# A change to a kernel

A Trainium2 kernel in Tile for eight cores. Each change is traced through the code before it is run; then its result is given, and at the end why.

## The inputs

From the reference program:

~~~python
D_MODEL = 1024
BATCH = 1
SEQ = 1024
DEPTH = 2
N_META = 16
CHUNK = 64
Q_BLOCK = 128
MIX_WIDTH = D_MODEL
LRU_WIDTH = MIX_WIDTH // 2
LRU_BLOCKS = 8
LRU_BLOCK_DIM = LRU_WIDTH // LRU_BLOCKS
LRU_CONV = 4
LRU_C = 8.0
ATT_WIDTH = MIX_WIDTH - LRU_WIDTH
DIFF_HEADS = 4
DIFF_HEAD_DIM = ATT_WIDTH // (2 * DIFF_HEADS)
V_HEAD_DIM = 2 * DIFF_HEAD_DIM
ROPE_THETA = 10000.0
D_FF = 3 * D_MODEL
FFN_CONV = 3
NORM_EPS = 1e-6
SUBLN_EPS = 1e-5
IN_WIDTH = 2 * LRU_WIDTH + 3 * ATT_WIDTH
NEG_INF = -1e30
kernel_name = "hymba_rglru_diffattn_convffn"
_drawn_inputs = setup_float32
def setup_float32(seed: int = 0) -> dict:
    key = jax.random.key(0)
    ks = jax.random.split(key, 26)
    f32 = jnp.float32
    L = DEPTH
    def nrm(k, shape, scale):
        return jax.random.normal(k, shape, f32) * scale
    def gain(k, shape):
        return 1.0 + 0.02 * jax.random.normal(k, shape, f32)
    u = jax.random.uniform(ks[13], (L, LRU_WIDTH), f32, 0.9, 0.999)
    s = u ** (1.0 / LRU_C)
    a_param = jnp.log(s) - jnp.log1p(-s)
    return {
        "x": nrm(ks[0], (BATCH, SEQ, D_MODEL), 1.0),
        "meta_tokens": nrm(ks[1], (N_META, D_MODEL), 1.0),
        "ln_mix_pre": gain(ks[2], (L, D_MODEL)),
        "ln_mix_post": gain(ks[3], (L, D_MODEL)),
        "ln_ffn_pre": gain(ks[4], (L, D_MODEL)),
        "ln_ffn_post": gain(ks[5], (L, D_MODEL)),
        "w_in": nrm(ks[6], (L, D_MODEL, IN_WIDTH), D_MODEL ** -0.5),
        "lru_conv_w": nrm(ks[7], (L, LRU_CONV, LRU_WIDTH), LRU_CONV ** -0.5),
        "lru_conv_b": nrm(ks[8], (L, LRU_WIDTH), 0.01),
        "lru_wa": nrm(ks[9], (L, LRU_BLOCKS, LRU_BLOCK_DIM, LRU_BLOCK_DIM), LRU_BLOCK_DIM ** -0.5),
        "lru_ba": nrm(ks[10], (L, LRU_BLOCKS, LRU_BLOCK_DIM), 0.01),
        "lru_wx": nrm(ks[11], (L, LRU_BLOCKS, LRU_BLOCK_DIM, LRU_BLOCK_DIM), LRU_BLOCK_DIM ** -0.5),
        "lru_bx": nrm(ks[12], (L, LRU_BLOCKS, LRU_BLOCK_DIM), 0.01),
        "lru_a_param": a_param,
        "lru_out_norm": gain(ks[14], (L, LRU_WIDTH)),
        "lam_q1": nrm(ks[15], (L, DIFF_HEAD_DIM), 0.1),
        "lam_k1": nrm(ks[16], (L, DIFF_HEAD_DIM), 0.1),
        "lam_q2": nrm(ks[17], (L, DIFF_HEAD_DIM), 0.1),
        "lam_k2": nrm(ks[18], (L, DIFF_HEAD_DIM), 0.1),
        "diff_subln": gain(ks[19], (L, V_HEAD_DIM)),
        "w_out": nrm(ks[20], (L, MIX_WIDTH, D_MODEL), MIX_WIDTH ** -0.5),
        "w_up": nrm(ks[21], (L, D_MODEL, 2 * D_FF), D_MODEL ** -0.5),
        "ffn_conv_w": nrm(ks[22], (L, FFN_CONV, D_FF), FFN_CONV ** -0.5),
        "ffn_conv_b": nrm(ks[23], (L, D_FF), 0.01),
        "w_down": nrm(ks[24], (L, D_FF, D_MODEL), D_FF ** -0.5),
    }
def setup_float32(seed=0):
    import zlib
    import numpy as np
    out = dict(_drawn_inputs(seed))
    spreads = {}
    factors = {'ln_ffn_post': 3.368,
     'lru_ba': 28.223,
     'lru_bx': 8.0,
     'lru_out_norm': 10.381,
     'lam_q2': 2.746,
     'diff_subln': 13.201,
     'ffn_conv_b': 6.987}
    for name, (base, spread) in spreads.items():
        noise = np.random.default_rng([zlib.crc32(name.encode()), seed]).standard_normal(out[name].shape)
        drawn = base * np.exp(spread * noise) if base else spread * noise
        out[name] = __import__('jax').numpy.asarray(drawn.astype(out[name].dtype))
    for name, factor in factors.items():
        out[name] = (out[name] * factor).astype(out[name].dtype)
    return out
def setup_inputs():
    return {k: jnp.asarray(v).astype(jnp.bfloat16) for k, v in setup_float32(0).items()}
~~~

## The kernel

This version passes the check below.

~~~python
import math
import ml_dtypes
import numpy as np
import concourse.bass as bass
from concourse import mybir
from concourse.expressions import smax
BF = mybir.dt.bfloat16
F32 = mybir.dt.float32
ACT = mybir.ActivationFunctionType
OP = mybir.AluOpType
AX = mybir.AxisListType
G = [list(range(8))]
D = 1024
NMETA = 16
TT = 1040
NS = (66, 64)
T0 = (0, 528)
TS = (528, 512)
NPB = ml_dtypes.bfloat16
def input_shard_spec():
    c8 = ("core_a", "core_b", "hbm")
    return {
        "lru_conv_w": (None, None, c8),
        "lru_conv_b": (None, c8),
        "lru_wa": (None, c8, None, None),
        "lru_ba": (None, c8, None),
        "lru_wx": (None, c8, None, None),
        "lru_bx": (None, c8, None),
        "lru_a_param": (None, c8),
        "ffn_conv_w": (None, None, c8),
        "ffn_conv_b": (None, c8),
    }
def _tables():
    ident = np.eye(128, dtype=np.float32)
    perm = np.zeros((128, 128), np.float32)
    for b in range(0, 128, 64):
        for i in range(32):
            perm[b + 32 + i, b + i] = 1.0
            perm[b + i, b + 32 + i] = 1.0
    inv = (1.0 / (10000.0 ** (np.arange(0, 64, 2, dtype=np.float32) / 64.0))).astype(np.float32)
    ang = np.arange(TT, dtype=np.float32)[None, :] * inv[:, None]
    c, s = np.cos(ang), np.sin(ang)
    cos = np.concatenate([c * 0.125, c * 0.125, c, c], 0)
    sin = np.concatenate([-s * 0.125, s * 0.125, -s, s], 0)
    qrow = np.zeros((9, TT), np.float32)
    krow = np.zeros((9, TT), np.float32)
    for i in range(8):
        b = NMETA + 128 * i
        qrow[i, b:b + 64] = 1.0
        krow[i, b + 64:b + 128] = -1e30
    krow[8, :] = 1.0
    sel = np.zeros((8, 82, 66), np.float32)
    for r in range(8):
        for f in range(66):
            if r == 0:
                sel[r, (66 + f) if f < 16 else f - 16, f] = 1.0
            else:
                sel[r, f, f] = 1.0
    t = lambda a: a.astype(NPB)
    return t(ident), t(perm), t(cos), t(sin), t(qrow), t(krow), t(sel)
def kernel(tc, ins, outs):
    nc = tc.nc
    V, S, PE, SP, PL = nc.vector, nc.scalar, nc.tensor, nc.sync, nc.gpsimd
    mult, add, sub, mx_ = OP.mult, OP.add, OP.subtract, OP.max
    ident_d, perm_d, cos_d, sin_d, qrow_d, krow_d, sel_d = [
        nc.inline_tensor(a, name=n) for a, n in zip(_tables(), ("t_id", "t_pm", "t_cos", "t_sin", "t_qr", "t_kr", "t_sel"))
    ]
    pid = SP.partition_id()
    pools = [
        tc.sbuf_pool(name="cst", bufs=1), tc.sbuf_pool(name="wts", bufs=1), tc.sbuf_pool(name="act", bufs=1),
        tc.psum_pool(name="big", bufs=2), tc.psum_pool(name="att", bufs=2), tc.psum_pool(name="acc", bufs=1),
    ]
    from contextlib import ExitStack
    with ExitStack() as st:
        cst, wts, sb, pbig, patt, pacc = [st.enter_context(p) for p in pools]
        def big(name="big"):
            return pbig.tile([128, 2, 512], F32, name="big", tag="big")
        def att(name="att"):
            return patt.tile([128, 512], F32, name="att", tag="att")
        ordered = mybir.DependencyInfo(mybir.DependencyClass.NoSync, mybir.DependencyReason.SCHED_ONLY)
        table = {"load": S.preload_act_table_set("natural_log_exp_and_others"), "base": [], "gelu": []}
        def base_act(out, in_, func, **kw):
            if table["gelu"]:
                ld = S.preload_act_table_set("natural_log_exp_and_others")
                for g in table["gelu"]:
                    tc.add_manual_dep(ld.ins, g.ins.name, ordered, reason="table order")
                table["load"], table["gelu"] = ld, []
            i = S.activation(out, in_, func, **kw)
            if table["load"] is not None:
                tc.add_manual_dep(i.ins, table["load"].ins.name, ordered, reason="table order")
            table["base"].append(i)
            return i
        def gelu_act(out, in_):
            i = S.activation(out, in_, ACT.Gelu_apprx_tanh)
            for b in table["base"]:
                tc.add_manual_dep(i.ins, b.ins.name, ordered, reason="table order")
            if not table["gelu"]:
                table["last"], table["base"] = table["base"], []
            else:
                for b in table["last"]:
                    tc.add_manual_dep(i.ins, b.ins.name, ordered, reason="table order")
            table["gelu"].append(i)
            return i
        xa = sb.tile([82, D], BF, name="xa", tag="xa")
        xb = sb.tile([64, D], BF, name="xb", tag="xb")
        sel = cst.tile([82, 66], BF, name="sel")
        ident = cst.tile([128, 128], BF, name="ident")
        SP.dma_start(out=xa[0:66, :], in_=ins["x"][0, bass.ds(smax(pid * 66 - 16, 0), 66), :])
        SP.dma_start(out=sel[:], in_=sel_d[bass.ds(pid, 1)].rearrange("o r f -> (o r) f"))
        S.dma_start(out=xa[66:82, :], in_=ins["meta_tokens"][:, :])
        S.dma_start(out=ident[:], in_=ident_d[:])
        SP.dma_start(out=xb[:], in_=ins["x"][0, bass.ds(pid * 64 + 512, 64), :])
        r128 = cst.tile([90, 128], BF, name="r128")
        r64 = cst.tile([40, 64], BF, name="r64")
        for i, n in enumerate(("ln_mix_pre", "ln_mix_post", "ln_ffn_pre", "ln_ffn_post")):
            S.dma_start(out=r128[16 * i:16 * i + 16], in_=ins[n].rearrange("l (k p) -> (l k) p", p=128))
        wi = [wts.tile([128, 8, 384], BF, name=f"wi{l}") for l in range(2)]
        wo = [wts.tile([128, 8, D], BF, name=f"wo{l}", tag="wo") for l in range(1)]
        wu = [wts.tile([128, 8, 768], BF, name=f"wu{l}", tag="wu") for l in range(1)]
        wd = [wts.tile([128, 24, D], BF, name=f"wd{l}", tag="wd") for l in range(1)]
        wo.append(wo[0]); wu.append(wu[0]); wd.append(wd[0])
        def load_wi(l, j):
            W = ins["w_in"][l].rearrange("(k p) c -> p k c", p=128)
            if j < 4:
                SPd = SP.dma_start(out=wi[l][:, :, j * 64:(j + 1) * 64], in_=W[:, :, bass.ds(pid * 64 + 512 * j, 64)])
            else:
                SPd = SP.dma_start(out=wi[l][:, :, 256:384], in_=W[:, :, bass.ds((pid // 2) * 128 + 2048, 128)])
            return SPd
        def load_wo(l, k):
            return SP.dma_start(out=wo[l][:, k], in_=ins["w_out"][l][k * 128:(k + 1) * 128, :])
        def load_wu(l, j):
            sec, kk = j // 4, j % 4
            W = ins["w_up"][l].rearrange("(k p) c -> p k c", p=128)
            return SP.dma_start(out=wu[l][:, 2 * kk:2 * kk + 2, sec * 384:(sec + 1) * 384],
                                in_=W[:, 2 * kk:2 * kk + 2, bass.ds(pid * 384 + 3072 * sec, 384)])
        def load_wd(l, k):
            return SP.dma_start(out=wd[l][:, k], in_=ins["w_down"][l][k * 128:(k + 1) * 128, :])
        for j in range(5):
            load_wi(0, j)
        pend = []
        for l in range(2):
            if l:
                pend += [(load_wi, l, j) for j in range(5)]
            pend += [(load_wo, l, k) for k in range(8)] + [(load_wu, l, j) for j in range(8)] + [(load_wd, l, k) for k in range(24)]
        def pump(n, on):
            for _ in range(n):
                if pend:
                    f, l, j = pend.pop(0)
                    d = f(l, j)
                    if on is not None:
                        tc.add_manual_dep(d.ins, on.ins.name, mybir.DependencyInfo(mybir.DependencyClass.Sync, mybir.DependencyReason.DATA), reason="pace")
        perm = cst.tile([128, 128], BF, name="perm")
        cos = cst.tile([128, TT], BF, name="cos")
        sin = cst.tile([128, TT], BF, name="sin")
        S.dma_start(out=perm[:], in_=perm_d[:])
        S.dma_start(out=cos[:], in_=cos_d[:])
        S.dma_start(out=sin[:], in_=sin_d[:])
        qT = cst.tile([128, TT], BF, name="qT")
        kT = cst.tile([128, TT], BF, name="kT")
        S.dma_start(out=qT[64:73], in_=qrow_d[:])
        S.dma_start(out=kT[64:73], in_=krow_d[:])
        SP.dma_start(out=r128[64:82], in_=ins["ffn_conv_w"].rearrange("l k (j p) -> (l k j) p", p=128))
        SP.dma_start(out=r128[82:88], in_=ins["ffn_conv_b"].rearrange("l (j p) -> (l j) p", p=128))
        SP.dma_start(out=r128[88:90], in_=ins["diff_subln"][:, :])
        SP.dma_start(out=r64[0:8, :], in_=ins["lru_conv_w"].rearrange("l k c -> (l k) c"))
        SP.dma_start(out=r64[8:10, :], in_=ins["lru_conv_b"][:, :])
        SP.dma_start(out=r64[10:12, :], in_=ins["lru_ba"].rearrange("l o c -> (l o) c"))
        SP.dma_start(out=r64[12:14, :], in_=ins["lru_bx"].rearrange("l o c -> (l o) c"))
        SP.dma_start(out=r64[14:16, :], in_=ins["lru_a_param"][:, :])
        for i, n in enumerate(("lam_q1", "lam_k1", "lam_q2", "lam_k2")):
            SP.dma_start(out=r64[16 + 2 * i:18 + 2 * i, :], in_=ins[n][:, :])
        SP.dma_start(out=r64[24:40, :], in_=ins["lru_out_norm"].rearrange("l (r c) -> (l r) c", c=64))
        wg = cst.tile([64, 2, 128], BF, name="wg")
        SP.dma_start(out=wg[:, :, 0:64], in_=ins["lru_wa"].rearrange("l o c d -> c (l o) d"))
        SP.dma_start(out=wg[:, :, 64:128], in_=ins["lru_wx"].rearrange("l o c d -> c (l o) d"))
        ones = cst.tile([128, 128], BF, name="ones")
        onesD = cst.tile([128, 128], BF, name="onesD")
        ones512 = cst.tile([128, 128], BF, name="ones512")
        ones128 = cst.tile([128, 128], BF, name="ones128")
        onesf = cst.tile([64, 128], F32, name="onesf")
        eps6 = cst.tile([128, 1], F32, name="eps6")
        eps5 = cst.tile([128, 1], F32, name="eps5")
        one_e = cst.tile([128, 1], F32, name="one_e")
        V.memset(onesD[:], 1.0 / 1024)
        V.memset(eps6[:], 1e-6)
        V.memset(ones[:], 1.0)
        V.memset(ones512[:], 1.0 / 512)
        V.memset(ones128[:], 1.0 / 128)
        V.memset(onesf[:], 1.0)
        V.memset(eps5[:], 1e-5)
        V.memset(one_e[:], 1.0 + 2.0 ** -23)
        vt = cst.tile([128, 9, 128], BF, name="vt")
        pTm = cst.tile([128, 512], BF, name="pTm")
        pTmm = cst.tile([128, 16], BF, name="pTmm")
        xr2 = cst.tile([128, TT + 8], BF, name="xr2")
        mixo = [cst.tile([128, 2, TS[s]], BF, name=f"mixo{s}") for s in range(2)]
        V.memset(vt[:, 0, :], 0.0)
        V.memset(pTm[:], 0.0)
        V.memset(pTmm[:], 0.0)
        V.memset(xr2[:, 0:4], 0.0)
        for s in range(2):
            V.memset(mixo[s][64:128, 1, :], 0.0)
        h = [cst.tile([128, 8, NS[s]], F32, name=f"h{s}") for s in range(2)]
        U = [cst.tile([128, 8, TS[s]], BF, name=f"U{s}") for s in range(2)]
        pc = cst.tile([128, 90], F32, name="pc")
        pc64 = cst.tile([128, 40], F32, name="pc64")
        tp = patt.tile([128, 90], BF, name="tp", tag="att")
        PE.transpose(tp[:, 0:90], r128[:], ident[0:90, 0:90])
        V.tensor_copy(pc[:], tp[:, 0:90])
        def gcol(kind, l):
            c = 16 * kind + 8 * l
            return pc[:, c:c + 8]
        def bc(ap, n):
            return ap.unsqueeze(2).broadcast_to((ap.shape[0], ap.shape[1], n))
        def params():
            tp2 = patt.tile([128, 40], BF, name="tp2", tag="att")
            PE.transpose(tp2[0:64, 0:40], r64[:], ident[0:40, 0:40])
            V.tensor_copy(pc64[0:64], tp2[0:64, 0:40])
            V.tensor_copy(pc64[64:128], tp2[0:64, 0:40])
            r = {}
            for l in range(2):
                for j in range(2):
                    t = cst.tile([128, 128], BF, name=f"cw{l}{j}")
                    for half in range(2):
                        tap = (3, 2, 1, 0)[2 * j + half]
                        for cc in range(2):
                            rows = slice(64 * half, 64 * half + 64)
                            V.tensor_scalar(out=t[rows, 64 * cc:64 * cc + 64], in0=ident[rows, 64 * half:64 * half + 64],
                                            scalar1=pc64[rows, 4 * l + tap:4 * l + tap + 1], scalar2=None, op0=mult)
                    r["cw", l, j] = t
            gb = cst.tile([128, 2], F32, name="gb")
            V.tensor_copy(gb[0:64, :], pc64[0:64, 10:12])
            V.tensor_copy(gb[64:128, :], pc64[64:128, 12:14])
            r["gb"] = gb
            ab = cst.tile([64, 2], F32, name="ab")
            V.scalar_tensor_tensor(out=ab[:], in0=pc64[0:64, 14:16], scalar=-1.0, in1=pc64[0:64, 14:16], op0=mult, op1=mx_)
            base_act(ab[:], ab[:], ACT.Exp, scale=-1.0)
            base_act(ab[:], ab[:], ACT.Ln, bias=1.0)
            am = cst.tile([64, 2], F32, name="am")
            V.tensor_scalar(out=am[:], in0=pc64[0:64, 14:16], scalar1=0.0, scalar2=None, op0=OP.min)
            V.tensor_tensor(out=am[:], in0=am[:], in1=ab[:], op=sub)
            ls8 = cst.tile([64, 2], F32, name="ls8")
            ls16 = cst.tile([64, 2], F32, name="ls16")
            V.tensor_scalar(out=ls8[:], in0=am[:], scalar1=8.0, scalar2=None, op0=mult)
            V.tensor_scalar(out=ls16[:], in0=am[:], scalar1=16.0, scalar2=None, op0=mult)
            r["ls8"], r["ls16"] = ls8, ls16
            pr = cst.tile([64, 4], F32, name="pr")
            V.tensor_tensor(out=pr[:, 0:2], in0=pc64[0:64, 16:18], in1=pc64[0:64, 18:20], op=mult)
            V.tensor_tensor(out=pr[:, 2:4], in0=pc64[0:64, 20:22], in1=pc64[0:64, 22:24], op=mult)
            lp = att()
            PE.matmul(lp[:, 0:4], onesf[:], pr[:], start=True, stop=True)
            le = cst.tile([128, 4], F32, name="le")
            base_act(le[:], lp[:, 0:4], ACT.Exp)
            nl = cst.tile([128, 2], F32, name="nl")
            V.tensor_tensor(out=nl[:], in0=le[:, 2:4], in1=le[:, 0:2], op=sub)
            sg = cst.tile([128, 2], F32, name="sg")
            for l in range(2):
                li = 0.8 - 0.6 * math.exp(-0.3 * l)
                V.tensor_scalar(out=nl[:, l:l + 1], in0=nl[:, l:l + 1], scalar1=-li, scalar2=None, op0=add)
                V.tensor_scalar(out=sg[:, l:l + 1], in0=pc[:, 88 + l:89 + l], scalar1=1.0 - li, scalar2=None, op0=mult)
            r["nl"], r["sg"] = nl, sg
            return r
        def gather(s, out, src, pat):
            with tc.collective(replica_groups=G, shared_outs=[out], sems=1, stream=f"s{s}") as cc:
                (recv,) = cc.sems
                inc = cc.remote_dma_broadcast_einops(out, src, remote_sem=recv, repeat=pat)
                cc.wait_inc(recv, inc, acquire=[out])
                return cc.last_trigger
        def alltoall(s, out, src, pat):
            with tc.collective(replica_groups=G, shared_outs=[out], sems=1, stream=f"s{s}") as cc:
                (recv,) = cc.sems
                inc = cc.remote_dma_broadcast_einops(out, src, remote_sem=recv, rearrange=pat)
                cc.wait_inc(recv, inc, acquire=[out])
                return cc.last_trigger
        def rstd_of(sq, n, s, epst=None):
            ps = att()
            for k in range(8):
                mm = PE.matmul(ps[:, :n], onesD[:], sq[:, k, :], start=(k == 0), stop=(k == 7))
            rs = sb.tile([128, n], F32, name="rs", tag=f"rs{s}")
            base_act(rs[:], ps[:, :n], ACT.Ln, bias=eps6[:])
            base_act(rs[:], rs[:], ACT.Exp, scale=-0.5)
            return rs
        def pre_norm(l, s, kind):
            n = NS[s]
            sq = sb.tile([128, 8, n], BF, name="sq", tag=f"sq{s}")
            S.activation(sq[:], h[s][:], ACT.Square)
            hg = sb.tile([128, 8, n], F32, name="hg", tag=f"hg{s}")
            V.tensor_tensor(out=hg[:], in0=h[s][:], in1=bc(gcol(kind, l), n), op=mult)
            rs = rstd_of(sq, n, s)
            u = sb.tile([128, 8, n], BF, name="u", tag=f"u{s}")
            V.tensor_tensor(out=u[:], in0=hg[:], in1=rs[:].unsqueeze(1).broadcast_to((128, 8, n)), op=mult)
            return gather(s, U[s][:].rearrange("p k (r f) -> p k r f", r=8), u[:], "R p k f -> S p k R f")
        def post_norm(l, s, kind, y):
            n = NS[s]
            yv = y[:, :, 0:4 * n].rearrange("p b (m f) -> p b m f", m=4)
            sq = sb.tile([128, 8, n], BF, name="sq", tag=f"sq{s}")
            S.activation(sq[:].rearrange("p (b m) f -> p b (m f)", b=2), y[:, :, 0:4 * n], ACT.Square)
            yg = sb.tile([128, 8, n], F32, name="hg", tag=f"hg{s}")
            for b in range(2):
                V.tensor_tensor(out=yg[:, 4 * b:4 * b + 4], in0=yv[:, b], in1=bc(gcol(kind, l)[:, 4 * b:4 * b + 4], n), op=mult)
            rs = rstd_of(sq, n, s)
            V.tensor_tensor(out=yg[:], in0=yg[:], in1=rs[:].unsqueeze(1).broadcast_to((128, 8, n)), op=mult)
            V.tensor_tensor(out=h[s][:], in0=h[s][:], in1=yg[:], op=add)
        def proj(l, s, m, ps):
            n4 = TS[s] // 2
            last = None
            for c in range(2):
                for k in range(8):
                    last = PE.matmul(ps[:, c, :n4], wi[l][:, k, 128 * m:128 * m + 128], U[s][:, k, c * n4:(c + 1) * n4],
                                     start=(k == 0), stop=(k == 7))
            return last
        def halves(t, s):
            return t.rearrange("p (c f) -> p c f", c=2)
        def stage_proj(l, s, P):
            T, t0 = TS[s], T0[s]
            n4 = T // 2
            ps = big()
            l0 = proj(l, s, 0, ps)
            S.activation(halves(xr2[0:64, 3 + t0:3 + t0 + T], s), ps[0:64, :, :n4], ACT.Copy)
            V.tensor_copy(halves(xr2[64:128, 4 + t0:4 + t0 + T], s), ps[0:64, :, :n4])
            gg = sb.tile([64, T], F32, name="gg", tag=f"gr{s}")
            gelu_act(halves(gg[:], s), ps[64:128, :, :n4])
            ps = big()
            l1 = proj(l, s, 1, ps)
            qk = sb.tile([128, T], BF, name="qk", tag="qk")
            S.activation(halves(qk[:], s), ps[:, :, :n4], ACT.Copy)
            ps = big()
            for c in range(2):
                PE.matmul(ps[:, c, :n4], perm[:], qk[:, c * n4:(c + 1) * n4], start=True, stop=True)
            t1 = sb.tile([128, T], BF, name="t1", tag="sql")
            t2 = sb.tile([128, T], BF, name="t2", tag="yk")
            V.tensor_tensor(out=t1[:], in0=qk[:], in1=cos[:, t0:t0 + T], op=mult)
            V.tensor_tensor(out=halves(t2[:], s), in0=ps[:, :, :n4], in1=halves(sin[:, t0:t0 + T], s), op=mult)
            V.tensor_tensor(out=qT[0:64, t0:t0 + T], in0=t1[0:64], in1=t2[0:64], op=add)
            V.tensor_tensor(out=kT[0:64, t0:t0 + T], in0=t1[64:128], in1=t2[64:128], op=add)
            off = NMETA if s == 0 else 0
            pv = att()
            for j in range(4):
                for k in range(8):
                    l2 = PE.matmul(pv[:, 128 * j:128 * j + 128], U[s][:, k, off + 128 * j:off + 128 * j + 128], wi[l][:, k, 256:384],
                                   start=(k == 0), stop=(k == 7))
            S.activation(vt[:, 1 + 4 * s:5 + 4 * s, :].rearrange("p j d -> p (j d)"), pv[:], ACT.Copy)
            if s == 0:
                pm = att()
                for k in range(8):
                    PE.matmul(pm[0:16, 0:128], U[s][:, k, 0:16], wi[l][:, k, 256:384], start=(k == 0), stop=(k == 7))
                S.activation(vt[0:16, 0, :], pm[0:16, 0:128], ACT.Copy)
            return gg, l0, l1, l2
        hprev = [None]
        def stage_lru(l, s, P, gr):
            T, t0 = TS[s], T0[s]
            n4 = T // 2
            pcv = big()
            for c in range(2):
                o = t0 + c * n4
                PE.matmul(pcv[:, c, :n4], P["cw", l, 0][:], xr2[:, 3 + o:3 + o + n4], start=True, stop=False)
                PE.matmul(pcv[:, c, :n4], P["cw", l, 1][:], xr2[:, 1 + o:1 + o + n4], start=False, stop=True)
            xc = sb.tile([128, T], BF, name="xc", tag=f"xc{s}")
            S.activation(halves(xc[:], s), pcv[:, :, :n4], ACT.Identity, bias=pc64[:, 8 + l:9 + l])
            pg = big()
            for c in range(2):
                PE.matmul(pg[:, c, :n4], wg[:, l, :], xc[0:64, c * n4:(c + 1) * n4], start=True, stop=True)
            z = sb.tile([128, T], F32, name="z", tag="z")
            V.tensor_scalar(out=halves(z[:], s), in0=pg[:, :, :n4], scalar1=P["gb"][:, l:l + 1], scalar2=-40.0, op0=add, op1=mx_)
            base_act(z[:], z[:], ACT.Exp, scale=-1.0)
            base_act(z[:], z[:], ACT.Ln, bias=1.0)
            base_act(z[:], z[:], ACT.Exp, scale=-1.0)
            a = sb.tile([64, T], F32, name="a", tag="lg")
            a2 = sb.tile([64, T], F32, name="a2", tag="a2")
            base_act(a2[:], z[0:64], ACT.Exp, scale=P["ls16"][:, l:l + 1])
            base_act(a[:], z[0:64], ACT.Exp, scale=P["ls8"][:, l:l + 1])
            base_act(a2[:], a2[:], ACT.Ln, scale=-1.0, bias=one_e[0:64])
            base_act(a2[:], a2[:], ACT.Exp, scale=0.5)
            ix = sb.tile([64, T], F32, name="ix", tag="ix")
            V.tensor_tensor(out=ix[:], in0=z[64:128], in1=xc[64:128], op=mult)
            V.tensor_tensor(out=ix[:], in0=ix[:], in1=a2[:], op=mult)
            hs = sb.tile([64, T], F32, name="hs", tag=f"hs{s}")
            V.tensor_tensor_scan(out=hs[:], data0=a[:], data1=ix[:], initial=(0.0 if s == 0 else hprev[0][:, TS[0] - 1:TS[0]]), op0=mult, op1=add)
            hprev[0] = hs
            V.tensor_tensor(out=mixo[s][0:64, 1, :], in0=hs[:], in1=gr[:], op=mult)
        def stage_att(l, s):
            t0 = T0[s]
            x0 = NMETA if s == 0 else t0
            i0 = 4 * s
            mxs = sb.tile([128, 5, 3], F32, name="mxs", tag="mxs")
            V.memset(mxs[:], -3e38)
            for j in range(4):
                i = i0 + j
                end = NMETA + 128 * (i + 1)
                cuts = [0] + [c for c in (400, 912) if c < end] + [end]
                for ci in range(len(cuts) - 1):
                    lo, hi = cuts[ci], cuts[ci + 1]
                    ps = att()
                    PE.matmul(ps[:, 0:hi - lo], qT[0:72, x0 + 128 * j:x0 + 128 * j + 128], kT[0:72, lo:hi], start=True, stop=True)
                    V.tensor_reduce(out=mxs[:, j, ci:ci + 1], in_=ps[:, 0:hi - lo], axis=AX.X, op=mx_)
            if s == 0:
                ps = att()
                PE.matmul(ps[:, 0:16], qT[0:72, 0:128], kT[0:72, 0:16], start=True, stop=True)
                V.tensor_reduce(out=mxs[:, 4, 0:1], in_=ps[:, 0:16], axis=AX.X, op=mx_)
            mc = sb.tile([128, 5], BF, name="mc", tag="mc")
            nq = 5 if s == 0 else 4
            V.tensor_reduce(out=mc[:, 0:nq], in_=mxs[:, 0:nq], axis=AX.X, op=mx_, negate=True)
            ps = att()
            for j in range(4):
                PE.matmul(ps[0:1, 128 * j:128 * j + 128], mc[:, j:j + 1], ident[:], start=True, stop=True)
            S.activation(qT[72 - 8 + 0:72 - 8 + 1, 0:1], qT[72 - 8 + 0:72 - 8 + 1, 0:1], ACT.Copy) if False else None
            mrow = sb.tile([1, 528], BF, name="mrow", tag="mrow")
            S.activation(mrow[:, 0:512], ps[0:1, 0:512], ACT.Copy)
            if s == 0:
                ps = att()
                PE.matmul(ps[0:1, 0:16], mc[:, 4:5], ident[:, 0:16], start=True, stop=True)
                S.activation(mrow[:, 512:528], ps[0:1, 0:16], ACT.Copy)
            o = pacc.tile([128, 512], F32, name="o", tag="o")
            den = pacc.tile([128, 512], F32, name="den", tag="den")
            tiles = list(range(0, i0 + 4))
            order = tiles + [-1]
            for idx, kt in enumerate(order):
                ks = 0 if kt < 0 else NMETA + 128 * kt
                c0 = 128 * (kt - i0) if kt > i0 else 0
                w = 512 - c0
                ps = att()
                PE.matmul(ps[:, 0:w], kT[0:72, ks:ks + 128], qT[0:72, x0 + c0:x0 + 512], start=True, stop=False)
                PE.matmul(ps[:, 0:w], ones[0:1, :], mrow[:, c0:512], start=False, stop=True)
                if kt < 0:
                    p = pTm
                    base_act(p[0:16, :], ps[0:16, 0:w], ACT.Exp)
                    vv = vt[:, 0, :]
                else:
                    p = sb.tile([128, 512], BF, name="pT", tag="pT", bufs=3)
                    base_act(p[:, c0:512], ps[:, 0:w], ACT.Exp)
                    vv = vt[:, 1 + kt, :]
                f, e = idx == 0, kt < 0
                PE.matmul(o[:, c0:512], vv, p[:, c0:512], start=f, stop=e, skip_group_check=True)
                PE.matmul(den[:, c0:512], ones[:], p[:, c0:512], start=f, stop=e, skip_group_check=True)
            rd = sb.tile([128, 528], F32, name="rd", tag="rd")
            base_act(rd[:, 0:512], den[:], ACT.Ln)
            if s == 0:
                ps = att()
                PE.matmul(ps[:, 0:16], kT[0:72, 0:128], qT[0:72, 0:16], start=True, stop=False)
                PE.matmul(ps[:, 0:16], ones[0:1, :], mrow[:, 512:528], start=False, stop=True)
                base_act(pTmm[0:16, :], ps[0:16, 0:16], ACT.Exp)
                om = att()
                PE.matmul(om[:, 0:16], vt[:, 0, :], pTmm[:], start=True, stop=True)
                PE.matmul(om[:, 16:32], ones[:], pTmm[:], start=True, stop=True)
                base_act(rd[:, 512:528], om[:, 16:32], ACT.Ln)
                base_act(rd[:], rd[:], ACT.Exp, scale=-1.0)
                V.tensor_tensor(out=mixo[s][:, 0, 0:16], in0=om[:, 0:16], in1=rd[:, 512:528], op=mult)
                V.tensor_tensor(out=mixo[s][:, 0, 16:528], in0=o[:], in1=rd[:, 0:512], op=mult)
            else:
                base_act(rd[:, 0:512], rd[:, 0:512], ACT.Exp, scale=-1.0)
                V.tensor_tensor(out=mixo[s][:, 0, :], in0=o[:], in1=rd[:, 0:512], op=mult)
        def exch_mix(l, s):
            n = NS[s]
            mr = sb.tile([128, 8, 2, n], BF, name="mr", tag=f"mr{s}")
            alltoall(s, mr[:], mixo[s][:].rearrange("p b (r f) -> p b r f", r=8), "R p b S f -> S p R b f")
            return mr
        def stage_out(l, s, P, mr):
            n = NS[s]
            od = sb.tile([128, 4, n], F32, name="od", tag="od")
            V.scalar_tensor_tensor(out=od[:], in0=mr[:, 1::2, 0, :], scalar=P["nl"][:, l:l + 1], in1=mr[:, 0::2, 0, :], op0=mult, op1=add)
            sql = sb.tile([128, 8, n], BF, name="sql", tag="sql")
            S.activation(sql[:], mr[:, :, 1, :], ACT.Square)
            sqo = sb.tile([128, 4, n], BF, name="sqo", tag="sqo")
            S.activation(sqo[:], od[:], ACT.Square)
            lg = sb.tile([64, 8, n], F32, name="lg", tag="lg")
            V.tensor_tensor(out=lg[:], in0=mr[0:64, :, 1, :], in1=bc(pc64[0:64, 24 + 8 * l:32 + 8 * l], n), op=mult)
            ps = att()
            for r in range(8):
                PE.matmul(ps[:, 0:n], ones512[:], sql[:, r, :], start=(r == 0), stop=(r == 7))
            PE.matmul(ps[:, n:5 * n], ones128[:], sqo[:].rearrange("p a f -> p (a f)"), start=True, stop=True)
            rs = sb.tile([128, 5 * n], F32, name="rsm", tag="rsm")
            base_act(rs[:, 0:n], ps[:, 0:n], ACT.Ln, bias=eps6[:])
            base_act(rs[:, n:5 * n], ps[:, n:5 * n], ACT.Ln, bias=eps5[:])
            base_act(rs[:], rs[:], ACT.Exp, scale=-0.5)
            yk = sb.tile([128, 8, n], BF, name="yk", tag="yk")
            for par in range(2):
                V.tensor_tensor(out=yk[64 * par:64 * par + 64, 0:4, :], in0=lg[:, par::2, :],
                                in1=rs[0:64, 0:n].unsqueeze(1).broadcast_to((64, 4, n)), op=mult)
            V.scalar_tensor_tensor(out=yk[:, 4:8, :].rearrange("p a f -> p (a f)"), in0=od[:].rearrange("p a f -> p (a f)"),
                                   scalar=P["sg"][:, l:l + 1], in1=rs[:, n:5 * n], op0=mult, op1=mult)
            y = big()
            for m in range(8):
                for kt in range(8):
                    mm = PE.matmul(y[:, m // 4, (m % 4) * n:(m % 4 + 1) * n], wo[l][:, kt, 128 * m:128 * m + 128], yk[:, kt, :],
                                   start=(kt == 0), stop=(kt == 7))
            post_norm(l, s, 1, y)
            return mm
        graw = [cst.tile([128, TT + 2], BF, name=f"graw{j}") for j in range(3)]
        for j in range(3):
            V.memset(graw[j][:, 0:2], 0.0)
        def stage_up(l, s):
            T, t0 = TS[s], T0[s]
            n4 = T // 2
            fo = sb.tile([128, 3, T], BF, name="fo", tag=f"fo{s}")
            ge = sb.tile([128, 3, T], BF, name="ge", tag="ge")
            marks = []
            c3s = []
            for j in range(3):
                ps = big()
                for c in range(2):
                    for k in range(8):
                        mm = PE.matmul(ps[:, c, :n4], wu[l][:, k, 128 * j:128 * j + 128], U[s][:, k, c * n4:(c + 1) * n4], start=(k == 0), stop=(k == 7))
                marks.append(mm)
                S.activation(halves(graw[j][:, 2 + t0:2 + t0 + T], s), ps[:, :, :n4], ACT.Copy)
                cw = lambda k: pc[:, 64 + 9 * l + 3 * k + j:65 + 9 * l + 3 * k + j]
                c1 = sb.tile([128, T], F32, name="c1", tag="z")
                V.tensor_scalar(out=c1[:], in0=graw[j][:, 2 + t0:2 + t0 + T], scalar1=cw(2), scalar2=pc[:, 82 + 3 * l + j:83 + 3 * l + j], op0=mult, op1=add)
                V.scalar_tensor_tensor(out=c1[:], in0=graw[j][:, 1 + t0:1 + t0 + T], scalar=cw(1), in1=c1[:], op0=mult, op1=add)
                c3 = sb.tile([128, T], BF, name="c3", tag="c3", bufs=3)
                V.scalar_tensor_tensor(out=c3[:], in0=graw[j][:, t0:t0 + T], scalar=cw(0), in1=c1[:], op0=mult, op1=add)
                c3s.append(c3)
            for j in range(3):
                gelu_act(ge[:, j, :], c3s[j][:])
            for j in range(3):
                ps = big()
                for c in range(2):
                    for k in range(8):
                        mm = PE.matmul(ps[:, c, :n4], wu[l][:, k, 384 + 128 * j:512 + 128 * j], U[s][:, k, c * n4:(c + 1) * n4], start=(k == 0), stop=(k == 7))
                marks.append(mm)
                V.tensor_tensor(out=halves(fo[:, j, :], s), in0=ps[:, :, :n4], in1=halves(ge[:, j, :], s), op=mult)
            return fo, marks
        def exch_ffn(l, s, fo):
            fr = sb.tile([128, 8, 3, NS[s]], BF, name="fr", tag=f"fr{s}")
            alltoall(s, fr[:], fo[:].rearrange("p j (r f) -> p j r f", r=8), "R p j S f -> S p R j f")
            return fr
        def stage_down(l, s, fr):
            n = NS[s]
            y = big()
            for m in range(8):
                for kt in range(24):
                    mm = PE.matmul(y[:, m // 4, (m % 4) * n:(m % 4 + 1) * n], wd[l][:, kt, 128 * m:128 * m + 128], fr[:, kt // 3, kt % 3, :],
                                   start=(kt == 0), stop=(kt == 23))
            post_norm(l, s, 3, y)
            return mm
        for s in range(2):
            n = NS[s]
            ps = big()
            for k in range(8):
                if s == 0:
                    PE.matmul(ps[:, k // 4, (k % 4) * n:(k % 4 + 1) * n], xa[:, 128 * k:128 * k + 128], sel[:], start=True, stop=True)
                else:
                    PE.matmul(ps[:, k // 4, (k % 4) * n:(k % 4 + 1) * n], xb[:, 128 * k:128 * k + 128], ident[0:64, 0:64], start=True, stop=True)
            V.tensor_copy(h[s][:].rearrange("p (b m) f -> p b (m f)", b=2), ps[:, :, 0:4 * n])
            tr = pre_norm(0, s, 0)
        P = params()
        pump(10, tr)
        def final(s):
            n = NS[s]
            hb = sb.tile([128, 8, n], BF, name="u", tag=f"u{s}")
            V.tensor_copy(hb[:], h[s][:])
            tps = patt.tile([128, 1024], BF, name="tpf", tag="att")
            for k in range(8):
                PE.transpose(tps[0:n, 128 * k:128 * k + 128], hb[:, k, :], ident[:])
            ho = sb.tile([66, D], BF, name="ho", tag="xa" if s == 0 else "xb")
            S.activation(ho[0:n, :], tps[0:n, :], ACT.Copy)
            fin = (wo[0][:] if s == 0 else wd[0][:, 0:8, :])
            gather(s, fin[0:n], ho[0:n], "R p f -> S p R f")
            if s == 0:
                SP.dma_start(out=outs[0][0, 0:50, :], in_=fin[16:66, 0, :])
                SP.dma_start(out=outs[0][0, 50:512, :].rearrange("(r i) d -> i r d", i=66), in_=fin[0:66, 1:8, :])
            else:
                SP.dma_start(out=outs[0][0, 512:1024, :].rearrange("(r i) d -> i r d", i=64), in_=fin[0:64])
        for l in range(2):
            grA, *mk = stage_proj(l, 0, P)
            for q in mk:
                pump(2, q)
            stage_lru(l, 0, P, grA)
            stage_att(l, 0)
            mrA = exch_mix(l, 0)
            grB, *mk = stage_proj(l, 1, P)
            for q in mk:
                pump(2, q)
            stage_lru(l, 1, P, grB)
            stage_att(l, 1)
            mrB = exch_mix(l, 1)
            q = stage_out(l, 0, P, mrA)
            pre_norm(l, 0, 2)
            pump(2, q)
            q = stage_out(l, 1, P, mrB)
            pre_norm(l, 1, 2)
            pump(2, q)
            foA, mk = stage_up(l, 0)
            for q in mk:
                pump(2, q)
            frA = exch_ffn(l, 0, foA)
            foB, mk = stage_up(l, 1)
            for q in mk:
                pump(2, q)
            frB = exch_ffn(l, 1, foB)
            q = stage_down(l, 0, frA)
            if l == 0:
                pre_norm(1, 0, 0)
            else:
                final(0)
            pump(1, q)
            q = stage_down(l, 1, frB)
            if l == 0:
                pre_norm(1, 1, 0)
                pump(15, q)
            else:
                final(1)
~~~

## The check

Each version is built for the chip and then run in the instruction-level simulator with its race detector on. The run must end, and the outputs must be finite and agree with the reference within bounds. A version can fail by a data race, a semaphore race, a deadlock, NaN or inf, wrong values, a read of memory that it has not written, or a refusal by the build. The simulator fills memory that was never written with NaN and refuses most reads of bytes that still belong to an earlier tile. Tile gives a tile its slot at its first write; tiles of one tag take their slots in the order in which the code first writes them, while other ready work may be reordered; a deadlock over slots is found when the kernel is built. The race detector takes semaphore waits and drains, with what follows from them, as order. Queue order serves between TensorE's matmuls and transposes, except in the row-tile case below; on another engine it does not order a compute instruction's write after an earlier compute instruction's read, whatever the distance. It also counts as data races, when nothing orders them, two engines on one PSUM bank and 32-partition quadrant, reads included; two matmuls from different row tiles of one tiling mode into one bank and quadrant; and two Pool instructions in which different Q7 cores both read or both write the same 16 partitions, the cores being counted from each operand's start partition. A wait on an engine's compute instruction covers its earlier compute instructions. Most reads of SBUF or PSUM bytes last written under another tensor's name are refused, padding included.

## Change 1, to the kernel above

~~~diff
--- before.py
+++ after.py
@@ -567,35 +567,35 @@
             stage_lru(l, 0, P, grA)
             stage_att(l, 0)
             mrA = exch_mix(l, 0)
+            if l == 1:
+                q = stage_down(0, 1, frB)
+                pre_norm(1, 1, 0)
+                pump(15, q)
             grB, *mk = stage_proj(l, 1, P)
             for q in mk:
                 pump(2, q)
             stage_lru(l, 1, P, grB)
-            stage_att(l, 1)
-            mrB = exch_mix(l, 1)
             q = stage_out(l, 0, P, mrA)
             pre_norm(l, 0, 2)
             pump(2, q)
-            q = stage_out(l, 1, P, mrB)
-            pre_norm(l, 1, 2)
-            pump(2, q)
+            stage_att(l, 1)
+            mrB = exch_mix(l, 1)
             foA, mk = stage_up(l, 0)
             for q in mk:
                 pump(2, q)
             frA = exch_ffn(l, 0, foA)
-            foB, mk = stage_up(l, 1)
-            for q in mk:
-                pump(2, q)
-            frB = exch_ffn(l, 1, foB)
+            q = stage_out(l, 1, P, mrB)
+            pre_norm(l, 1, 2)
+            pump(2, q)
             q = stage_down(l, 0, frA)
             if l == 0:
                 pre_norm(1, 0, 0)
             else:
                 final(0)
             pump(1, q)
-            q = stage_down(l, 1, frB)
-            if l == 0:
-                pre_norm(1, 1, 0)
-                pump(15, q)
-            else:
-                final(1)
+            foB, mk = stage_up(l, 1)
+            for q in mk:
+                pump(2, q)
+            frB = exch_ffn(l, 1, foB)
+        stage_down(1, 1, frB)
+        final(1)
~~~

### Trace

1. Diff, hunk by hunk.
 - Added `if l == 1:` block: `stage_down(0, 1, frB)`, `pre_norm(1, 1, 0)` and `pump(15, q)` move into layer 1, after `exch_mix(1, 0)`. It touches `wd`, tag `fr1`, `U[1]`, `h[1]` and the list `pend`.
 - `stage_att(l, 1)` and `exch_mix(l, 1)` move below `stage_out(l, 0, ...)`. Touched: `patt`, `pacc`, `mixo[1]`, tag `mr1`.
 - `stage_out(l, 1, ...)` with `pre_norm(l, 1, 2)` and its `pump(2, q)` moves below `exch_ffn(l, 0, foA)`.
 - `stage_up(l, 1)`, its pump loop and `exch_ffn(l, 1, foB)` move below `stage_down(l, 0, frA)`.
 - `stage_down(1, 1, frB)` and `final(1)` move after the loop.

2. Hunk 1, `frB` and `U[1]`. `frB` is made at the end of the l=0 trip and read in l=1; tag `fr1` is next written by `exch_ffn(1, 1)`, later. `pre_norm(1, 1, 0)` writes `U[1]` before `stage_proj(1, 1)` reads it, and after `stage_up(0, 1)` has read layer 0's contents. `h[1]` gets its layer 0 FFN residual first. These data are in order.

3. Hunk 2, order of slots. `stage_lru(l, 1)` finishes with `z`, `lg`, `a2` and `ix` before `stage_out(l, 0)` takes `lg`, `sql` and `yk`. `mixo[1][0:64, 1, :]` is written by the recurrence and half 0 by `stage_att(l, 1)`, both before `exch_mix(l, 1)`. Nothing here holds a slot while waiting for a later trace point.

4. Act table edges. `gelu_act` depends only on base activations traced earlier, and a new table load only on earlier gelus. Moving whole stages keeps every edge pointing backwards, so no cycle arises.

5. The weights are the remaining question, since `pump` pops loads in trace order and five pump sites changed place. `pend` holds for l=0: `wo` indices 0–7, `wu` 8–15, `wd` 16–39. For l=1: `wi` 40–44, `wo` 45–52, `wu` 53–60, `wd` 61–84. `wo`, `wu` and `wd` are one tile for both layers. Does each load precede its reader?

6. Counting, layer 0, new order. `pump(10, tr)`: 10. `stage_proj(0, 0)` returns three marks, two loads each: 16. `stage_proj(0, 1)`: 22. `stage_out(0, 0)` needs index 7, present; `pump(2, q)`: 24. `stage_up(0, 0)` needs index 15, present; six marks give 12 loads: 36. `stage_out(0, 1)` then pumps 2: 38. Now `stage_down(0, 0, frA)` is traced.

7. It runs `for kt in range(24)` with `wd[l][:, kt, 128 * m:128 * m + 128]`. Loads issued are indices 0 to 37, so `wd` has k = 0 to 21. For kt = 0 and kt = 12 the slices are written. For kt = 22 and kt = 23 (indices 38 and 39) no DMA has yet been traced. Before the change `stage_up(0, 1)` stood earlier and its 12 loads brought the count to 50, covering index 39.

8. Could another write fill those slices? `wd` is in pool `wts`, `bufs=1`, a tag of its own; its only other writer is the gather of `final(1)`, at the end, and that touches `0:8`. Index 38 comes with `pump(1, q)` after `stage_down(0, 0)`, with a dependency on its last matmul, and index 39 inside `stage_up(0, 1)`. So the loads follow the reads on every schedule, and each of the 128 partitions holds 2 × 1024 bf16 elements never written when TensorE reads them as stationary operand, for all eight values of m.

9. The rest of the count. 38 + 1 + 12 = 51 at the end of layer 0, so `wi(1)` is complete. Layer 1: 57 after `stage_proj(1, 0)`, with `wu(1)` starting after `stage_up(0, 1)`. `stage_down(0, 1)` finds layer 0's `wd` complete; `pump(15, q)` follows, reaching 72, so `wd(1)` starts at index 61 after that read. Then 78, 80, and 85 within `stage_up(1, 0)`, before `stage_down(1, 0)`. No overwriting by layer 1 is premature.

10. `final(0)` reuses `wo[0]` after `stage_out(1, 1)` has read it, and `final(1)` reuses `wd[0]` after `stage_down(1, 1)`. Both close by trace order.

11. Weighing: one fault, certain on every schedule: `stage_down(0, 0)` reads `wd` slices 22 and 23 before any write. No deadlock or build refusal was found ahead of it. The simulator fill there is NaN, so NaN in `y` would be the consequence; the forecast is the read of unwritten memory itself.

Verdict before the run: it reads memory that it has not written, or goes out of bounds (chance of passing: 3 in 100).

### Result

The version read memory that it had not written, or went out of bounds.

~~~text
concourse.bass_interp.WorkerFailure: Worker process crashed during simulation: 1 (exit code 1), 3 (exit code 1), 4 (exit code 1), 5 (exit code 1), 6 (exit code 1), 7 (exit code 1), 8 (exit code 1)
Worker 1 raised RuntimeError: Attempt to read data for sbuf tensor wd0_134 (id: 16) accessed memory that's uninitialized
(The other workers' errors are in this exception's `raised`, and on stderr.)
~~~

## Trying a fix

Steps 7 and 8 of the trace found this fault. The message from worker 1 names `wd0_134`, the `wd0` tile, whose slices 22 and 23, indices 38 and 39, still lack their loads when `stage_down(0, 0, frA)` reads them. The repair must issue both loads earlier.

~~~diff
--- before.py
+++ after.py
@@ -587,5 +587,5 @@
             q = stage_out(l, 1, P, mrB)
             pre_norm(l, 1, 2)
-            pump(2, q)
+            pump(4, q)
             q = stage_down(l, 0, frA)
             if l == 0:
~~~

Now 40 loads precede `stage_down(0, 0)`, so `wd` is complete. Layer 0 ends at 53, one short of loading `wu(1)` index 53. `stage_proj(1, 0)` brings 59, so `wd(1)` at index 61 stays behind `stage_down(0, 1)`. Then 74, 80, 82 and 85 cover layer 1. Space is unchanged. The remaining risk is a fault of the reordered collectives that the crash hid; the traced dependencies all point backwards, so a pass is favoured. Chance of passing: 87 in 100.

The patched version passed the check.

The run confirms that two more loads before `stage_down(0, 0, frA)` close the fault and that the reordered stages pass; it was not run on a chip. The patch cures it and gives up no stage move. Later loads come two entries sooner, and 59 are issued before `stage_down(0, 1, frB)`, short of the 61 at which layer 1's `wd` begins. `pump(12, tr)` would also give 40.

## Why change 1 failed

The rule is in the code: `pump` only traces the next entries of `pend`, so the counts standing before a reader decide whether its weights are written. Before the change, the pumps of `stage_up(0, 1)` stood ahead of this reader.

A chip would be harmed too: index 38 is paced after that stage's last matmul and index 39 is traced later still, so TensorE would multiply by whatever bytes lay in SBUF. That is not run.

The trace in hindsight. The forecast was right. Step 7 decided it with 38 loads against 40 needed; the counts of steps 6 and 9 hold as well.

Step 5 is false in "five pump sites changed place": the diff moves three, those after `stage_out(l, 1)` and `stage_up(l, 1)` and the `pump(15, q)`.

Step 8 is inexact in "its only other writer is the gather of `final(1)`": `load_wd(1, k)` writes the same tile too, slices 22 and 23 at indices 83 and 84, later than the read, so the finding stands.

The failing run settles an unwritten read of the `wd` tile, and the pass of the patched version bears out the count. No step rested on a left-out line.

To carry over. When stages are reordered around a shared queue of paced weight loads, recount the loads issued before each reader and compare that with the last index the reader needs and, where a later layer loads into the same tile, with the first index that overwrites it.
